# A change to a kernel

A Trainium2 kernel in raw Bass. Each change is traced through the code before it is run; then its result is given, and at the end why.

## The inputs

From the reference program:

~~~python
D_MODEL = 1024
BATCH = 1
SEQ = 128
DEPTH = 2
DEC_BATCH = 1
DEC_SEQ = 512
PAST_LEN = 128
GRID_W = 64
N_EVEN = (DEPTH + 1) // 2
N_ODD = DEPTH // 2
N_MOD = 6
RMS_EPS = 1e-6
ROPE_THETA = 10000.0
NEG_INF = -1e30
Q_BLOCK = 128
CONV_DIM = 512
CONV_W = 3
HEAD_DIM_B = 64
N_HEADS_B = 8
N_KV_B = 2
WINDOW = 128
BAND_BLOCK = 128
EVEN_IN = 3 * CONV_DIM + (N_HEADS_B + 2 * N_KV_B) * HEAD_DIM_B
EVEN_OUT = CONV_DIM + N_HEADS_B * HEAD_DIM_B
N_HEADS_C = 8
Q_LORA = 384
KV_LORA = 256
NOPE_C = 64
ROPE_C = 32
V_DIM_C = 64
MLA_SCALE = (NOPE_C + ROPE_C) ** -0.5
CHUNK = 128
N_GROUPS_D = 4
GROUP_DIM_D = 128
D_D = N_GROUPS_D * GROUP_DIM_D
ODD_IN = Q_LORA + KV_LORA + ROPE_C + 2 * D_D
ODD_OUT = N_HEADS_C * V_DIM_C + D_D
PEER_HEADS = 8
PEER_DK = 256
N_KEYS = 128
N_EXPERTS = N_KEYS * N_KEYS
PEER_TOPK = 16
PEER_BLOCK = 128
kernel_name = "hybrid_diffusion_prefix_step"
~~~

The reference program's inputs, by name, type and shape:

~~~text
x_prompt: float32 [1, 128, 1024]
x_sample: float32 [1, 512, 1024]
cache_attn_k: float32 [1, 1, 128, 2, 64]
cache_attn_v: float32 [1, 1, 128, 2, 64]
cache_mla_ckv: float32 [1, 1, 128, 256]
cache_mla_krope: float32 [1, 1, 128, 32]
c: float32 [1, 1024]
c_ctx: float32 [1024]
w_mod: float32 [2, 1024, 6144]
b_mod: float32 [2, 6144]
g_norm1: float32 [2, 1024]
g_norm2: float32 [2, 1024]
ev_w_in: float32 [1, 1024, 2304]
ev_conv_w: float32 [1, 3, 512]
ev_sink: float32 [1, 8]
ev_w_out: float32 [1, 1024, 1024]
od_w_in: float32 [1, 1024, 1696]
od_g_qnorm: float32 [1, 384]
od_w_uq: float32 [1, 384, 768]
od_g_kvnorm: float32 [1, 256]
od_w_ukv: float32 [1, 256, 1024]
od_g_sgu: float32 [1, 512]
od_w_spatial: float32 [1, 4, 128, 128]
od_b_spatial: float32 [1, 4, 128]
od_w_out: float32 [1, 1024, 1024]
peer_wq: float32 [2, 1024, 2048]
peer_subkeys: float32 [2, 8, 2, 128, 128]
peer_u: float32 [2, 16384, 1024]
peer_v: float32 [2, 16384, 1024]
g_final: float32 [1024]
~~~

## The kernel

This version passes the check below. Parts that the changes do not touch are left out, as marked.

~~~python
import concourse.bass as bass
from concourse import mybir
from contextlib import ExitStack
P = 128
D, KD = 1024, 8
NP_TOK, NL_TOK = 128, 512
T, NT = 640, 5
HALF = 320
NKEY, PICKS = 128, 128
NH = 8
EPS = 1e-6
SCALE_B, SCALE_C = 64.0 ** -0.5, 96.0 ** -0.5
SPLIT, FOUND = 8, 8
GROUP = 4
NEG = -1.0e30
def plan():
    chunks, products = [], []
    def add(layer, kind, n, made=1, size=1024, together=False):
# ... lines 19 to 40 left out
def slots():
    slot, before, loads, had = [], [], [], {}
    start = {l: next(n for n, c in enumerate(CHUNKS) if c[:2] == (l, "u")) for l in range(2)}
    for n, chunk in enumerate(CHUNKS):
        w = (n - start[chunk[0]]) % SPLIT
        last, count = had.get(w, (None, 0))
# ... lines 47 to 56 left out
def build(nc, a):
    F, R, U32, BF = mybir.dt.float32, mybir.dt.float32r, mybir.dt.uint32, mybir.dt.bfloat16
    ALU, ACT, AX = mybir.AluOpType, mybir.ActivationFunctionType, mybir.AxisListType
    ctx = ExitStack()
    with ctx:
# ... lines 62 to 64 left out
        end = [base]
        def at(name, shape, off, dt=F):
            return nc.alloc_sbuf_tensor_at(name, shape, dt, offset=off)
        def sb(name, shape, dt=F):
# ... lines 69 to 73 left out
            off = end[0]
            end[0] += (size + 31) // 32 * 32
            return at(name, shape, off, dt)
        def sem(name):
            return ctx.enter_context(nc.semaphore(name))
        SPOTS = NKEY * P * NL_TOK
        BY_DVE = 10
        FIRST_MOD = 16
        x = sb("x", [P, KD, T])
        act_at = end[0]
# ... lines 84 to 87 left out
        w_lo = at("w_lo", [P, SPLIT, 1024], end[0] - SPLIT * 4096, R)
        ident = sb("ident", [P, P])
        ones = sb("ones", [P, P])
        iota = sb("iota", [P, P])
        iota_b = sb("iota_b", [P, P], BF)
        mask_at = end[0]
        mask = sb("mask", [P, 384])
        perm = sb("perm", [P, P])
        rope_at = end[0]
        rope = sb("rope", [P, 2, NL_TOK])
# ... lines 98 to 102 left out
        sink = sb("sink", [P, NH])
# ... lines 104 to 106 left out
        ss = sb("ss", [P, 8])
        c_cols = sb("c_cols", [P, KD, 2])
        tok = sb("tok", [P, 1])
        tokens, asides = sb("tokens", [P, NT - 1]), sb("asides", [P, NT - 1])
        tmp_at = end[0]
        tmp = sb("tmp", [P, 2, T])
        rstd = sb("rstd", [P, T])
        picks = at("picks", [P, 3, NT, PICKS], tmp_at)
        a_out_at = end[0]
        a_out = sb("a_out", [P, 2, T])
        work = end[0]
        room = base + slab_bytes - work
# ... lines 119 to 127 left out
        vv = at("vv", [P, NT, 512], work + 20480)
# ... lines 129 to 131 left out
        ckv_old = at("ckv_old", [P, 2, P], work + 45568)
        kr = at("kr", [32, T], work + 46592)
        kr_rope = at("kr_rope", [32, 2, NL_TOK], work + 49152)
# ... lines 135 to 141 stand in the diff
        ckv_hi = at("ckv_hi", [P, 2, 768], act_at + 15360, R)
        ckv_lo = at("ckv_lo", [P, 2, 768], act_at + 21504, R)
        k_head = at("k_head", [96, 2, 768], act_at + 27648)
        q_head = at("q_head", [96, 2, T], act_at + 33792)
        c_all = at("c_all", [P, 2, D], work + 54272)
        w_mod = at("w_mod", [P, BY_DVE, D], act_at)
# ... lines 148 to 151 left out
        w_mod_v = [at(f"w_mod_v{i}", [P, D], act_at + 32768 + 4096 * i) for i in range(2)]
        w_mod_u = at("w_mod_u", [P, 4, D], work + 16384)
        unread_u = at("unread_u", [P, 2, D], work + 32768)
        unread = at("unread", [P, D], a_out_at)
        scores = at("scores", [P, NT, 16, NKEY], work)
        subk = at("subk", [P, 16, NKEY], work + 40960)
        cand = at("cand", [P, NH, 16, 16], work + 40960)
# ... lines 159 to 164 stand in the diff
        part_f = at("part_f", [P, NH, 16], work + 53760)
        gate_v = at("gate_v", [P, NT - 1, PICKS], work + 8192)
# ... lines 167 to 173 stand in the diff
        p_los = at("p_los", [P, SPLIT, NL_TOK], act_at + 16384, R)
        found = at("found", [P, FOUND, D], work + 16384)
        total = at("total", [P, D], a_out_at)
        unread_v = at("unread_v", [P, D], tmp_at)
        where = at("where", [P, 2, PICKS], work + 45056)
        where_i = at("where_i", [P, 2, PICKS], rope_at, U32)
        pick_act = at("pick_act", [P, PICKS], rope_at + 1024)
        part_now = at("part_now", [P, 8], rope_at + 1536)
        p_out = [at("p_out0", [P, 512], mask_at), at("p_out1", [P, 512], rope_at + 2048)]
        l_out = [at(f"l_out{i}", [P, NL_TOK], a_out_at + 2048 * i) for i in range(2)]
# ... lines 184 to 188 left out
        aux = [ctx.enter_context(nc.psum_tensor(f"aux{i}", [P, 2, 512], F)) for i in range(2)]
        const_in = sem("const_in")
        const1_in, cache_in, cache1_in = sem("const1_in"), sem("cache_in"), sem("cache1_in")
# ... lines 192 to 202 left out
        mod_v_in = [sem(f"mod_v_in{i}") for i in range(2)]
# ... lines 204 to 208 left out
        h_ready, hi_ready, lo_ready = sem("h_ready"), sem("hi_ready"), sem("lo_ready")
        rope_done, rope_applied = sem("rope_done"), sem("rope_applied")
        s_done, s_read = sem("s_done"), sem("s_read")
# ... lines 212 to 218 stand in the diff
        subk_in = sem("subk_in")
        shifted, exp_done, picks_ready = sem("shifted"), sem("exp_done"), sem("picks_ready")
        zero_ready, zero_out = sem("zero_ready"), [sem(f"zero_out{l}") for l in range(2)]
# ... lines 222 to 235 left out
        MODS_U = 16
        MODS_AT = 14 * SPLIT
        MODS_LATE = 8
        MODS_B, MODS_D, MODS_C = range(16, 26), range(26, 32), range(32, 40)
# ... lines 240 to 249 stand in the diff
        UM = {l: product_at(l, "u") for l in range(2)}
        IN = {l: product_at(l, "in") for l in range(2)}
        DZV = product_at(1, "dzv")
# ... lines 253 to 257 left out
        NUNIT = NT * NH
        OCTETS = PICKS // 8
        FOURS = NKEY // GROUP
        V_BANKS = [(b, h) for b in ("aux1", "aux0", "acc0", "acc1") for h in range(2)]
        ADDS = [("latent", k) for k in range(4)] + [("prompt", k) for k in range(4)] + \
               [(side, k) for k in range(4, KD) for side in ("latent", "prompt")]
# ... lines 264 to 272 left out
        def s_bank(u):
            return aux[0][:, u % 2, :]
# ... lines 275 to 281 left out
        def wait(eng, s, value):
            if not isinstance(value, int) or value > 0:
# ... lines 284 to 288 left out
        def input_by_both(l, c):
            return SPLIT_BOTH * l + c - LATE + 1
        def value_by_both(l, c):
            return SPLIT_BOTH * l + NKEY - LATE + c + 1
        def last_use(n):
# ... lines 294 to 296 left out
            if kind == "u":
                return made_p, NKEY // GROUP * layer + i // GROUP + 1
            return made, past
        def v_bank(dt):
            name, h = V_BANKS[dt]
            return {"aux1": aux[1], "aux0": aux[0], "acc0": acc[0], "acc1": acc[1]}[name][:, h, :]
# ... lines 303 to 320 left out
        def _(sp):
            def load_chunk(n):
                if BEFORE[n] is not None:
                    sp.wait_ge(*last_use(BEFORE[n]))
                sp.dma_start(landing(SLOT[n], CHUNKS[n][3]), source(n)).then_inc(raw_in[SLOT[n]], 16)
            for n in range(2):
                load_chunk(n)
            for n in range(BY_DVE):
                if n < FIRST_MOD - BY_DVE:
                    sp.dma_start(w_mod0[:, n], a["w_mod0"][n]).then_inc(mod_in[BY_DVE + n], 16)
                sp.dma_start(w_mod[:, n], a["w_mod"][0, n]).then_inc(mod_in[n], 16)
            def used(tile):
                return tile + 1 - (FIRST_MOD - BY_DVE)
            for l in range(2):
                for n in range(0 if l else 1, len(CHUNKS)):
                    if CHUNKS[n][0] == l and CHUNKS[n][1] not in ("u", "v"):
                        if n >= 2:
                            load_chunk(n)
                        if l == 0 and n in B_BESIDE:
                            for k in MODS_B[2 * (n - 1):2 * n]:
                                if n > 1:
                                    sp.wait_ge(mod_used, used(k - 2))
                                sp.dma_start(w_mod_b[:, k % 2], a["w_mod"][0, k]).then_inc(mod_b_in[k % 2], 16)
                        if l == 0 and n in D_BESIDE:
                            i = D_BESIDE.index(n)
                            if i == 0:
                                sp.wait_ge(lo_ready, KD)
                            if i >= 2:
                                sp.wait_ge(mod_used, used(MODS_D[i - 2]))
                            sp.dma_start(w_mod_d[i % 2][:], a["w_mod"][0, MODS_D[i]]).then_inc(mod_d_in[i % 2], 16)
                        if l == 0 and n in C_BESIDE:
                            for i in range(*C_BESIDE[n]):
                                if i == 0:
                                    sp.wait_ge(pv_done, NUNIT)
                                    sp.wait_ge(conv_ready, 4)
                                    sp.wait_ge(state_out, 32)
                                if i >= 3:
                                    sp.wait_ge(mod_used, used(MODS_C[i - 3]))
                                sp.dma_start(w_mod_c[:, i % 3], a["w_mod"][0, MODS_C[i]]).then_inc(mod_c_in[i % 3], 16)
                def load_inputs(i, u):
                    if isinstance(i, int) and i == 0:
                        sp.wait_ge(*last_use(BEFORE[UC[l] + u]))
                    else:
                        sp.wait_ge(made_p, FOURS * l + u // GROUP - 1 + 2 * i)
                    sp.dma_start(landing(u), a["u"][l, bass.ds(u + SPLIT * i, 1)].rearrange("o p n -> (o p) n"))\
                      .then_inc(raw_in[u], 16)
                def load_modulation(t):
                    if t >= 4:
                        sp.wait_ge(mod_u_used, t - 3)
                    rows = a["w_mod"][0, 40 + t] if t < MODS_LATE else a["w_mod"][1, t - MODS_LATE]
                    sp.dma_start(w_mod_u[:, t % 4, :], rows).then_inc(mod_u_in[t % 4], 16)
                for u in range(SPLIT):
                    load_inputs(0, u)
                with sp.Fori(1, MODS_AT // SPLIT if l == 0 else BODIES) as i:
                    for u in range(SPLIT):
                        load_inputs(i, u)
                if l == 0:
                    sp.wait_ge(shifted, NT)
# ... lines 379 to 383 left out
                    for t in range(NKEY - MODS_AT + 4, MODS_LATE + MODS_U):
                        load_modulation(t)
                def load_values(c, u):
                    slot = u
                    sp.dma_start(landing(slot), a["v"][l, bass.ds(c, 1)].rearrange("o p n -> (o p) n"))\
                      .then_inc(raw_in[slot], 16)
                def load_ag(c, u):
                    if not (isinstance(c, int) and c < 4):
                        sp.wait_ge(p_lo, NKEY * l + c - 3)
                    for w, rows in enumerate((a["act_s"][l, bass.ds(c, 1), :, P:T], gate_rows[l][bass.ds(c, 1)])):
                        sp.dma_start(ag[:, u % 4, w], rows.rearrange("o p n -> (o p) n")).then_inc(ag_in[u % 4], 16)
                for u in range(GROUP):
                    sp.wait_ge(*last_use(BEFORE[VC[l] + u]))
                    load_values(u, u)
                for t in range(NT - 1):
                    sp.wait_ge(spots_out[t], 16 * PICKS * (l + 1))
                for s in range(2):
                    sp.wait_ge(a_st[s], 16 * (A_ALL[s] * l + SPLIT // 2))
                for u in range(GROUP):
                    load_ag(u, u)
                for u in range(GROUP, SPLIT):
                    sp.wait_ge(*last_use(BEFORE[VC[l] + u]))
# ... lines 406 to 416 stand in the diff
                        sp.wait_ge(v_done, NKEY * l - SPLIT + u + 1 + SPLIT * i)
                        load_values(u + SPLIT * i, u)
                        if l == 0 and u in (0, 4):
                            sp.wait_ge(mod_v_used, 2 * i + u // 4 - 1)
                            sp.dma_start(w_mod_v[u // 4][:], a["w_mod"][1, bass.ds(MODS_U + u // 4 + 2 * i, 1)]
                                         .rearrange("o p n -> (o p) n")).then_inc(mod_v_in[u // 4], 16)
            for k in range(KD):
                sp.wait_ge(y_ready, k + 1)
                sp.dma_start(a["y"][:, k, :], y[:, k, :]).then_inc(y_out, 16)
            sp.wait_ge(y_out, 16 * KD)
            sp.wait_ge(state_out, 16 * 4)
        @block.gpsimd
        def _(pool):
# ... lines 430 to 438 left out
            def split_loop(l):
                first = UC[l]
                with pool.Fori(0, LATE // SPLIT) as i:
# ... lines 442 to 482 left out
            for l in range(2):
                if l:
                    pool.wait_ge(mod_v_used, 48 - MODS_U)
# ... lines 486 to 495 left out
        def _(pe):
# ... lines 497 to 660 left out
            def out_and_route(l):
# ... lines 662 to 665 left out
                def keys(i):
# ... lines 667 to 670 left out
                    if n >= 2:
                        pe.wait_ge(sc_read, n - 1)
# ... lines 673 to 682 left out
            def experts(l):
# ... lines 684 to 703 left out
                def four_chunks(c, i, far, split, split_value):
                    for j in range(GROUP + 1):
                        if j < GROUP:
# ... lines 707 to 709 left out
                        else:
                            steps = prompt_steps(c // GROUP + far // GROUP * i, c % SPLIT, c // GROUP % 2)
                        for _ in steps:
# ... lines 713 to 717 left out
                def early(i):
                    for c in (0, GROUP):
                        four_chunks(c, i, SPLIT, lo_done, by_pool)
                def late(i):
                    for c in (LATE, LATE + GROUP):
# ... lines 723 to 726 left out
                with pe.Fori(1, LATE // SPLIT) as i:
                    early(i)
                with pe.Fori(0, (NKEY - LATE) // SPLIT) as i:
# ... lines 730 to 739 left out
                def values(i, first=False, past=SPLIT):
                    for u in range(past):
                        chunk_ready(i, u)
                        for dt in range(KD):
                            if first and u == 0 and dt == 0:
                                pe.wait_ge(sc_read, 16 * (l + 1))
# ... lines 746 to 752 left out
                values(0, first=True)
                with pe.Fori(1, BODIES - 1) as i:
                    values(i)
                values(BODIES - 1, past=GROUP)
                for u in range(GROUP, SPLIT):
                    chunk_ready(BODIES - 1, u)
                for dt in range(KD):
                    for u in range(GROUP, SPLIT):
# ... lines 761 to 786 left out
            pe.wait_ge(const1_in, 16 * N_CONST1)
            for t in range(NT):
                pe.wait_ge(vv_ready, t + 1)
# ... lines 790 to 798 stand in the diff
            pe.matmul(aux[1][0:32, 1, :], perm[0:32, 96:128], kr[:, NP_TOK:T],
                      start=True, stop=True).then_inc(rope_done, 1)
            pe.wait_ge(lat_lo, 5)
# ... lines 802 to 805 left out
            flat0 = [b[:].rearrange("p a n -> p (a n)") for b in (aux[0], acc[0])]
            flat1 = aux[1][:].rearrange("p a n -> p (a n)")
            def head_product(h, which):
# ... lines 809 to 816 left out
                for half in range(2):
                    mm = linear(acc[1][0:width, half, 0:cols], w, width, kt, hi, lo,
                                slice(half * cols, (half + 1) * cols), off)
                mm.then_inc(made, 1)
            def head_turn(h):
                has_taken(pe, HEAD + 2 * h)
                pe.matmul(acc[1][0:96, 0, :], perm[0:96, 0:96], q_head[:, h % 2, NP_TOK:T],
# ... lines 824 to 844 left out
            for v in range(NUNIT):
                h, b = divmod(v, NT)
                if h + 1 < NH:
# ... lines 848 to 872 left out
        def _(act):
            act.dma_start(c_cols[:], a["c_cols"]).then_inc(c_cols_in, 16)
            act.dma_start(c_all[:], a["c_all"]).then_inc(c_in, 16)
            act.dma_start(ones[:], a["ones"]).then_inc(ones_in, 16)
# ... lines 877 to 881 left out
            for dst, name in ((b_mod, "b_mod"), (g_norm, "g_norm"), (ident, "ident"), (iota, "iota"),
                              (mask, "mask"), (perm, "perm0"), (rope, "rope0"),
                              (sink, "sink"), (conv_w, "conv_w"), (g_small, "g_small")):
                act.dma_start(dst[:], a[name]).then_inc(const_in, 16)
# ... lines 886 to 902 left out
            def high(n):
                l, row = n // 2, (0, 3)[n % 2]
                for k in range(KD):
                    act.wait_ge(h_ready, KD * n + k + 1)
                    for c, cols in ((0, slice(0, P)), (1, slice(P, T))):
                        h = tmp[:, k % 2, cols]
# ... lines 909 to 911 left out
                    act.activation(a_hi[:, k, :], tmp[:, k % 2, :], ACT.Copy).then_inc(hi_ready, 1)
# ... lines 913 to 945 left out
            def store_zeros(l, n):
                if n == 0:
                    act.wait_ge(zero_ready, l + 1)
                keys = slice(NKEY // ZEROS * n, NKEY // ZEROS * (n + 1))
                act.dma_start(gate_rows[l][keys].rearrange("e p t -> p e t"),
                              zeros[l][:].unsqueeze(1).to_broadcast([P, NKEY // ZEROS, NL_TOK]))\
                   .then_inc(zero_out[l], 16)
            for u in range(NUNIT + 4):
                if u % 2 == 0 and u // 2 < ZEROS:
                    store_zeros(0, u // 2)
                if 3 <= u < NUNIT + 3:
# ... lines 957 to 961 left out
                    act.activation(pt_sb[:, v % 2, 0:n], aux[1][:, 0, 0:n], ACT.Copy).then_inc(pt_ready, 1)
                if u >= 4:
                    v = u - 4
                    j, s, b = UNITS0[v]
                    rows = slice(64 * s, 64 * s + 64)
                    act.wait_ge(pv_done, v + 1)
                    act.activation(y[rows, 4 + j, b * P:(b + 1) * P], aux[1][rows, 1, 0:P], ACT.Copy)\
                       .then_inc(pv_read, 1)
                if conv_done(u - 3) is not None:
# ... lines 971 to 978 left out
                if u in MIXED_AT:
                    k = MIXED_AT.index(u)
# ... lines 981 to 985 left out
            def out_and_route(l):
                act.wait_ge(pv_read, NUNIT * (l + 1))
                act.dma_start(subk[:], a["subk"][l]).then_inc(subk_in, 16)
# ... lines 989 to 995 stand in the diff
                if l == 0:
                    act.wait_ge(mod_used, MODS_D.stop - (FIRST_MOD - BY_DVE))
# ... lines 998 to 1001 left out
                for i in range(16):
# ... lines 1003 to 1005 left out
                    take(m, halves(tmp[:, i % 2, :]), feature(m))
            def experts(l):
# ... lines 1008 to 1015 left out
                def prompt(g, k):
                    act.wait_ge(made_p, FOURS * l + g + 1)
                    if not (isinstance(g, int) and g < 2 and l == 0):
# ... lines 1019 to 1025 left out
                def group(g, i, splits):
                    for j in range(GROUP):
                        c = GROUP * g + j
                        m0 = UM[l] + c
                        activation(c % 2, m0, m0 + 1 + SPLIT * i, A_ALL[c % 2] * l + c // 2 + 4 * i,
                                   m0 // 2 + 1 + 4 * i, SPLIT * i + c)
                        if splits:
                            for k in ((), (0,), (1,), (2, 3))[j]:
                                high_u(GROUP * (g + 1) + k, i)
                    prompt(g + 2 * i, g % 2)
                def exponentials(n):
                    act.wait_ge(shifted, NT * l + n + 1)
                    gate_in = picks[:, 2, ROUTED[n], :]
                    act.activation(gate_in, gate_in, ACT.Exp).then_inc(exp_done, 1)
                def bodies(first, past):
# ... lines 1041 to 1051 stand in the diff
                group(30, 0, True)
                def high_v(i, u):
                    slot = u
                    act.wait_ge(raw_in[slot], 16 * LOADS[VC[l] + u] + 16 * i)
                    act.activation(w_hi[:, slot, :], landing(slot), ACT.Copy).then_inc(hi_v, 1)
                def high_p(i, u):
                    n = NKEY * l + u + SPLIT * i
                    act.wait_ge(p_made, n + 1)
                    if isinstance(i, int) and i == 0:
# ... lines 1061 to 1064 left out
                for c in range(NKEY - GROUP, NKEY):
# ... lines 1066 to 1080 left out
                        high_v(i, u)
            out_and_route(0)
            experts(0)
# ... lines 1084 to 1091 stand in the diff
            high(2)
            for i in range(3):
                m, n = DZV + i, min(2, NT - 2 * i)
                take(m, vv[:, 2 * i:2 * i + n, :], acc[m % 2][:, 0:n, :], ACT.Gelu_apprx_tanh)
# ... lines 1096 to 1098 left out
            for t in range(NT):
                if t:
                    act.wait_ge(ss_ready, t)
                act.activation(rstd[:, 0:512], vv[:, t, :], ACT.Square, accum_out=ss[:, t:t + 1])\
# ... lines 1103 to 1147 left out
            flat0 = [b[:].rearrange("p a n -> p (a n)") for b in (aux[0], acc[0])]
            flat1 = aux[1][:].rearrange("p a n -> p (a n)")
# ... lines 1150 to 1156 left out
            for u in range(NUNIT + 2):
                if u >= 2:
# ... lines 1159 to 1161 left out
                    rows = slice(64 * (h % 2), 64 * (h % 2) + 64)
                    if h + 1 < NH and b in (0, 2):
# ... lines 1164 to 1184 left out
        def _(dve):
            steps = [0]
            def note(ins):
                ins.then_inc(dve_step, 1)
                steps[0] += 1
            def settle():
                dve.wait_ge(dve_step, steps[0])
            def step(ins):
                note(ins)
                settle()
# ... lines 1195 to 1202 left out
            def add_square(k):
# ... lines 1204 to 1207 left out
                dve.tensor_tensor(rstd[:], rstd[:], tmp[:, q % 2, :], ALU.add).then_inc(sq_used, 1)
# ... lines 1209 to 1219 left out
            def add_to_x(k, l, row, banks, free):
                parts = [(slice(0, P), banks[0][:, 0:P], 0), (slice(P, HALF), banks[0][:, P:HALF], 1),
                         (slice(HALF, T), banks[1][:, 0:HALF], 1)]
                for i, (cols, src, c) in enumerate(parts):
                    ins = dve.scalar_tensor_tensor(x[:, k, cols], src, mod[:, l, KD * row + k, c:c + 1],
# ... lines 1225 to 1282 left out
            def conv_in(j):
# ... lines 1284 to 1289 left out
                note(dve.tensor_tensor(u_pad[:, 1:129], bank[:, 0, 0:P], gate_c[:, 0:P], ALU.mult))
                note(dve.tensor_tensor(u_pad[:, 131:323], bank[:, 0, P:HALF], gate_c[:, P:HALF], ALU.mult))
# ... lines 1292 to 1299 left out
            def conv_out(j):
                has_taken(dve, IN[0] + 6 + 3 * j)
                note(dve.tensor_tensor(y[:, j, 0:P], y[:, j, 0:P], conv[:, 0:P], ALU.mult))
# ... lines 1303 to 1307 left out
            for u in range(NUNIT + 3):
                if u - 2 in MIXED_AT:
                    low_part(MIXED_AT.index(u - 2), 1)
# ... lines 1311 to 1318 left out
                if u < NUNIT:
# ... lines 1320 to 1325 left out
                    if b > 0:
                        note(ins)
                        skip = P * (local(b)[0] - b)
                        ins = dve.scalar_tensor_tensor(s_sb[:, u % 4, P:n], s_bank(u)[:, P:n], SCALE_B,
# ... lines 1330 to 1332 left out
                    step(dve.reduce_max(st[:, 0:1], s_sb[:, u % 4, 0:n], AX.X))
                    dve.tensor_scalar(st[:, 1:2], st[:, 0:1], sink[:, hd:hd + 1], -1.0, ALU.max, ALU.mult)\
                       .then_inc(neg_ready, 1)
                for after, piece in enumerate((conv_in, conv_sum, conv_out)):
                    c = conv_done(u - 4 - after)
                    if c is not None and c % 3 == 2:
                        piece(c // 3)
                if u in D_AT:
                    i = D_AT.index(u)
                    modulate_next(MODS_D[i], w_mod_d[i % 2][:], mod_d_in[i % 2], i // 2 + 1)
            def out_and_route(l):
# ... lines 1344 to 1367 left out
                for i in range(16):
                    n = 16 * l + i
                    dve.wait_ge(sc_done, n + 1)
# ... lines 1371 to 1377 stand in the diff
                    for h in range(heads):
                        note(dve.max(values[:, h, r], data(h)))
                    settle()
                    spend()
                    for h in range(heads):
                        note(dve.max_index(indices[:, h, r], values[:, h, r], data(h)))
                    settle()
                    spend()
                    if half == 0:
                        for h in range(heads):
                            note(dve.match_replace(data(h), values[:, h, r], data(h), NEG))
                        settle()
                        spend()
            def low_u(l, c):
                dve.wait_ge(hi_v, input_by_both(l, c))
                dve.tensor_tensor(w_lo[:, c % SPLIT, :], landing(c % SPLIT), w_hi[:, c % SPLIT, :].bitcast(F),
# ... lines 1394 to 1400 stand in the diff
                        lows[0] += 1
                def spend(us):
                    if spent[0] is not None:
# ... lines 1404 to 1424 stand in the diff
                        step(dve.tensor_tensor(cand[:], cand[:],
                                               side[1][:, :, s, :].unsqueeze(2).to_broadcast(four), ALU.mult))
                        step(dve.tensor_reduce(picks[:, s, t, :].rearrange("p (h k) -> p h k", h=NH), cand[:],
                                               AX.X, ALU.add))
                        spend(4.6)
                    gate = picks[:, 2, t, :].rearrange("p (h k) -> p h k", h=NH)
# ... lines 1431 to 1439 stand in the diff
                    step(dve.tensor_reduce(sums, every, AX.X, ALU.add))
                    step(dve.reciprocal(sums, sums))
                    step(dve.tensor_tensor(every, every, sums.unsqueeze(2).to_broadcast([P, NH, 16]), ALU.mult))
                def place_gates(t):
                    share(t)
                    expert, gate, total = some[:], picks[:, 2, t, :], gate_v[:, t - 1, :]
                    note(dve.tensor_copy(total, gate))
                    note(dve.memset(repeated[:], 0.0))
                    step(dve.scalar_tensor_tensor(expert, picks[:, 1, t, :], float(P), picks[:, 0, t, :],
                                                  ALU.mult, ALU.add))
                    spend(1.5)
                    for h in range(1, NH):
# ... lines 1452 to 1466 stand in the diff
                    step(dve.tensor_scalar(aside[:], iota[:], asides[:, t - 1:t], None, ALU.add))
                    step(dve.tensor_tensor(aside[:], aside[:], spot[:], ALU.subtract))
                    step(dve.tensor_tensor(aside[:], aside[:], repeated[:], ALU.mult))
                    step(dve.tensor_tensor(spot[:], spot[:], aside[:], ALU.add))
                    dve.tensor_copy(spot_i[:, t - 1, :], spot[:]).then_inc(spots_ready, 1)
# ... lines 1472 to 1482 stand in the diff
                place_gates(4)
                share(0)
# ... lines 1485 to 1493 left out
                for c in range(lows[0], NKEY):
# ... lines 1495 to 1497 left out
                if l == 0:
                    for t in range(NKEY - MODS_AT, MODS_LATE + MODS_U):
                        modulate_u(t)
                    dve.wait_ge(mod_u_used, MODS_LATE + MODS_U)
# ... lines 1502 to 1508 left out
            def experts(l):
# ... lines 1510 to 1519 left out
                def modulate_v(i, s):
                    dve.wait_ge(mod_v_in[s], 16 + 16 * i)
                    for c in range(2):
                        wait(dve, mod_v_sum, 2 * s + c + 4 * i)
                        dve.tensor_tensor_reduce(out=unread_v[:], in0=w_mod_v[s][:], in1=c_all[:, c, :], scale=1.0,
                                                 scalar=0.0, op0=ALU.mult, op1=ALU.add,
                                                 accum_out=mod_v[:, s, c:c + 1]).then_inc(mod_v_sum, 1)
                    dve.wait_ge(mod_v_sum, 2 * s + 2 + 4 * i)
                    dve.tensor_copy(mod[:, 1, bass.ds(MODS_U + s + 2 * i, 1), :], mod_v[:, s:s + 1, :])\
                       .then_inc(mod_v_used, 1)
# ... lines 1530 to 1534 left out
                def parts(q, half):
                    dve.wait_ge(act_in[half], 64 * (OCTETS * l + 1) + 64 * q)
                    cols = slice(4 * half, 4 * half + 4)
                    dve.tensor_tensor(part_now[:, cols], pick_act[:, bass.ds(8 * q + 4 * half, 4)],
                                      picks[:, 2, 0, bass.ds(8 * q + 4 * half, 4)], ALU.mult)\
                       .then_inc(part_ready, 1)
                    dve.wait_ge(part_ready, 2 * OCTETS * l + half + 1 + 2 * q)
                def add_row(q, half, j, first=False):
                    k = PICKS * l + 4 * half + j + SPLIT * q
                    u = 4 * half + j
# ... lines 1545 to 1548 left out
                           .then_inc(added, 1)
                    else:
                        dve.scalar_tensor_tensor(total[:], found[:, u, :], part_now[:, u:u + 1], total[:],
# ... lines 1552 to 1559 stand in the diff
                        add_row(q, half, u % 4, first and u % 4 == 0)
                    low_p(i, u)
                    if not (isinstance(i, int) and i == 0):
# ... lines 1563 to 1567 left out
                def body(i):
                    for u in range(SPLIT):
                        half = (u // 4 + 1) % 2
                        chunk(i, u, i - 1 if half else i, half)
# ... lines 1572 to 1582 left out
                for n, (side, k) in enumerate(ADDS):
                    if side == "latent":
# ... lines 1585 to 1588 left out
                        cols, src, c = slice(P, T), v_bank(k), 1
                    else:
                        dve.wait_ge(total_turned, l + 1)
                        cols, src, c = slice(0, P), v_bank(k // 4)[:, k % 4 * P:(k % 4 + 1) * P], 0
                    dve.scalar_tensor_tensor(x[:, k, cols], src, mod[:, l, 40 + k, c:c + 1], x[:, k, cols],
                                             ALU.mult, ALU.add).then_inc(v_taken, 1)
                    if side == "prompt" and k >= 2:
                        add_square(k - 1)
                dve.wait_ge(v_taken, 16 * (l + 1))
                if l == 0:
                    dve.wait_ge(mod_v_used, 48 - MODS_U)
# ... lines 1600 to 1610 left out
            dve.wait_ge(const1_in, 16 * N_CONST1)
            for t in range(NT):
                dve.scalar_tensor_tensor(vv[:, t, :], vv[:, t, :], ss[:, t:t + 1], g_sgu[:], ALU.mult, ALU.mult)\
                   .then_inc(vv_ready, 1)
# ... lines 1615 to 1618 left out
                                             ALU.mult, ALU.mult).then_inc(lat_norm, 1)
                dve.wait_ge(lat_norm, first + tiles)
            for c in range(2):
# ... lines 1622 to 1630 stand in the diff
                    [(t[:, k, 0:P], slice(0, P)), (ckv_old[:, k, :], slice(P, 2 * P)),
                     (t[:, k, P:T], slice(2 * P, 768))]
                for src, cols in parts:
                    ins = dve.tensor_tensor(lo[:, k, cols], src, hi[:, k, cols].bitcast(F), ALU.subtract)
                    if cols.stop < parts[-1][1].stop:
                        note(ins)
                ins.then_inc(lat_lo, 1)
            dve.wait_ge(cache1_in, 16 * 4)
            rotate(5, kr[:, NP_TOK:T], aux[1][0:32, 1, :], kr_rope, 32)
            for i in range(2):
                note(dve.tensor_copy(k_head[64:96, i, 0:P], kr[:, 0:P]))
                ins = dve.tensor_copy(k_head[64:96, i, 2 * P:768], kr[:, P:T])
                if i == 0:
                    note(ins)
            ins.then_inc(kr_ready, 1)
            flat0 = [b[:].rearrange("p a n -> p (a n)") for b in (aux[0], acc[0])]
            def turn_head(h):
                rotate(6 + h, q_head[:, h % 2, NP_TOK:T], acc[1][0:96, 0, :], rope[0:96], 96)
            turn_head(0)
            for u in range(NUNIT + 2):
                if u >= 2:
# ... lines 1652 to 1658 left out
                    if h + 1 < NH and b == 1:
                        turn_head(h + 1)
                if u < NUNIT:
                    n, st = (P if u % NT == 0 else T), stat[:, u % 2, :]
                    dve.wait_ge(s_done, NUNIT + u + 1)
                    step(dve.reduce_max(st[:, 0:1], flat0[u % 2][:, 0:n], AX.X))
# ... lines 1665 to 1672 left out
def constants():
    import numpy as np
    f = np.float32
    out = {"ident": np.eye(P, dtype=f), "ones": np.ones((P, P), f),
           "iota": np.tile(np.arange(NKEY, dtype=f), (P, 1))}
    q, k = np.arange(P)[:, None], np.arange(3 * P)[None, :]
    out["mask"] = np.where(np.abs(k - P - q) <= P, 0.0, NEG).astype(f)
# ... lines 1680 to 1693 left out
    rope1, perm1 = np.zeros((P, 2, NL_TOK), f), np.zeros((P, P), f)
    rope1[0:64, 0] = 1.0
    rope1[64:96, 0], rope1[64:96, 1] = cos, sin
    perm1[64:96, 64:96] = swap(32)
    perm1[0:32, 96:128] = swap(32)
    out["rope1"], out["perm1"] = rope1, perm1
    out["rope_k"] = np.stack([cos, sin], axis=1)
    return {n: np.ascontiguousarray(v, dtype=f) for n, v in out.items()}
def layout(i):
# ... lines 1703 to 1713 left out
    o["w_mod"] = i["w_mod"].transpose(0, 2, 1).reshape(2, 48, P, D)
    o["w_mod0"] = chunks(i["w_mod"][0][:, 10 * P:16 * P])
# ... lines 1716 to 1751 left out
def kernel(**inputs):
# ... lines 1753 to 1759 left out
    data = layout({n: _np.asarray(v) for n, v in inputs.items()})
# ... lines 1761 to 1777 left out
~~~

## The check

Each version is built for the chip and then run in the instruction-level simulator with its race detector on. The run must end, and the outputs must be finite and agree with the reference within bounds. A version can fail by a data race, a semaphore race, a deadlock, NaN or inf, wrong values, a read of memory that it has not written, or a refusal by the build. The simulator fills memory that was never written with NaN and refuses most reads of bytes that still belong to an earlier tile.

## Change 1, to the kernel above

~~~diff
--- before.py
+++ after.py
@@ -135,7 +135,7 @@
         p_sb = at("p_sb", [P, 2, T], work + 46592)
         pt1 = at("pt1", [P, T], work + 51712)
         ws_t = at("ws_t", [P, 4, P], work)
-        b_s = at("b_s", [1, 4, P], work + 2048)
+        b_s = at("b_s", [P, 4, P], work + 2048)
         g_sgu = at("g_sgu", [P, 512], work + 4096)
         cq_hi = at("cq_hi", [P, 3, T], act_at, R)
         cq_lo = at("cq_lo", [P, 3, T], act_at + 7680, R)
@@ -159,6 +159,10 @@
         top_v = at("top_v", [P, 16, 16], work + 49152)
         top_i = at("top_i", [P, 16, 16], work + 50176, U32)
         top_f = at("top_f", [P, 16, 16], work + 51200)
+        tops = {1: (top_v, top_i), 2: (at("top_v2", [P, 16, 16], a_out_at + 4096), at("top_i2", [P, 16, 16], work + 53248, U32)),
+                3: (at("top_v3", [P, 16, 16], rope_at), at("top_i3", [P, 16, 16], rope_at + 1024, U32))}
+        cand_1 = at("cand_1", [P, 16, 16], rope_at + 2048)
+        part_1 = at("part_i1", [P, NH, 16], work + 49152, U32), at("part_f1", [P, NH, 16], work + 49664)
         best = at("best", [P, NH, 16], work + 52224)
         place = at("place", [P, NH, 16], work + 52736, U32)
         part_i = at("part_i", [P, NH, 16], work + 53248, U32)
@@ -167,7 +171,7 @@
         spot_i = at("spot_i", [P, NT - 1, PICKS], work + 10240, U32)
         spot, repeated = at("spot", [P, PICKS], work + 49152), at("repeated", [P, PICKS], work + 49664)
         aside, some = at("aside", [P, PICKS], work + 50176), at("some", [P, PICKS], work + 50688)
-        same, same_g = at("same", [P, 16 * 112], work + 40960), at("same_g", [P, 16 * 112], work + 16384)
+        same = at("same", [P, 16 * 112], work + 40960)
         zeros = [at(f"zeros{l}", [P, NL_TOK], work + (34368, 54272)[l]) for l in range(2)]
         ag = at("ag", [P, 4, 2, NL_TOK], work)
         p_his = at("p_his", [P, SPLIT, NL_TOK], act_at, R)
@@ -212,7 +216,7 @@
         neg_ready, e_ready, p_ready = sem("neg_ready"), sem("e_ready"), sem("p_ready")
         pt_done, pt_ready, pv_done, pv_read = sem("pt_done"), sem("pt_ready"), sem("pv_done"), sem("pv_read")
         state_out = sem("state_out")
-        mix_done, mix_read, vv_ready = sem("mix_done"), sem("mix_read"), sem("vv_ready")
+        mix_done, mix_read, vv_ready, gated = sem("mix_done"), sem("mix_read"), sem("vv_ready"), sem("gated")
         conv_ready, ss_ready, ss_inv, ss_root = sem("conv_ready"), sem("ss_ready"), sem("ss_inv"), sem("ss_root")
         lat_norm, lat_hi, lat_lo, kr_ready = sem("lat_norm"), sem("lat_hi"), sem("lat_lo"), sem("kr_ready")
         sc_done, sc_read = sem("sc_done"), sem("sc_read")
@@ -240,10 +244,10 @@
         B_BESIDE, D_BESIDE = range(1, 6), (8, 9, 11, 12, 14, 16)
         C_BESIDE = {25: (0, 5), 26: (5, 6), 27: (6, 7), 28: (7, 8)}
         D_AT = (4, 10, 12, 19, 21, 28)
-        LATE = 24
+        LATE = 16
         SPLIT_BOTH = NKEY - LATE + NKEY
         ROUTED = (1, 2, 3, 4, 0)
-        EXP_AT = (12, 24, 40, 56, 72)
+        EXP_AT = (4, 24, 48, 64, 80)
         ZEROS = 16
         OUT = {l: product_at(l, "out") for l in range(2)}
         WQ = {l: product_at(l, "wq") for l in range(2)}
@@ -406,11 +410,11 @@
                     load_values(u, u)
                 for s in range(2):
                     sp.wait_ge(a_st[s], 16 * A_ALL[s] * (l + 1))
-                if l == 0:
-                    for u in range(2):
-                        sp.dma_start(w_mod_v[u][:], a["w_mod"][1, MODS_U + u]).then_inc(mod_v_in[u], 16)
                 for u in range(GROUP, SPLIT):
                     load_ag(u, u)
+                    if l == 0 and u < GROUP + 2:
+                        sp.dma_start(w_mod_v[u - GROUP][:], a["w_mod"][1, MODS_U + u - GROUP])\
+                          .then_inc(mod_v_in[u - GROUP], 16)
                 with sp.Fori(1, BODIES) as i:
                     for u in range(SPLIT):
                         load_ag(u + SPLIT * i, u)
@@ -790,9 +794,8 @@
                 if t >= 2:
                     pe.wait_ge(mix_read, t - 1)
                 for g in range(4):
-                    out = aux[1][:, t % 2, g * P:(g + 1) * P]
-                    pe.matmul(out, vv[:, t, g * P:(g + 1) * P], ws_t[:, g, :], start=True, stop=False)
-                    mm = pe.matmul(out, ones[0:1, :], b_s[:, g, :], start=False, stop=True)
+                    mm = pe.matmul(aux[1][:, t % 2, g * P:(g + 1) * P], vv[:, t, g * P:(g + 1) * P], ws_t[:, g, :],
+                                   start=True, stop=True)
                 mm.then_inc(mix_done, 1)
             pe.wait_ge(mix_read, NT)
             has_taken(pe, IN[1] + 5)
@@ -989,7 +992,7 @@
                 if l == 0:
                     act.wait_ge(conv_ready, 4)
                 else:
-                    act.wait_ge(mix_read, NT)
+                    act.wait_ge(gated, NT)
                 act.wait_ge(made, OUT[l])
                 for k in range(0 if l else KD - 1, KD):
                     act.activation(a_hi[:, k, :], y[:, k, :], ACT.Copy).then_inc(hi_ready, 1)
@@ -1041,11 +1044,11 @@
                     with act.Fori(0, past - first) as i:
                         for g in (2 * first, 2 * first + 1):
                             group(g, i, True)
-                for g in range(3):
+                for g in range(EXP_AT[0] // GROUP):
                     group(g, 0, False)
                 exponentials(0)
-                for g in range(3, 6):
-                    group(g, 0, g == 5)
+                for g in range(EXP_AT[0] // GROUP, EXP_AT[1] // GROUP):
+                    group(g, 0, g + 1 >= LATE // GROUP)
                 for n in range(1, NT):
                     exponentials(n)
                     bodies(EXP_AT[n] // SPLIT, EXP_AT[n + 1] // SPLIT if n < NT - 1 else BODIES - 1)
@@ -1084,8 +1087,9 @@
             def x_complete(l):
                 return lambda k: act.wait_ge(v_taken, 16 * l + ADDS.index(("prompt", k)) + 1)
             squares(x, complete=x_complete(0))
-            for dst, name in ((perm, "perm1"), (rope, "rope1"), (ws_t, "ws_t"), (b_s, "b_s"), (g_sgu, "g_sgu")):
+            for dst, name in ((perm, "perm1"), (rope, "rope1"), (ws_t, "ws_t"), (g_sgu, "g_sgu")):
                 act.dma_start(dst[:], a[name]).then_inc(const1_in, 16)
+            act.dma_start(b_s[:], a["b_s"].to_broadcast([P, 4, P])).then_inc(const1_in, 16)
             root()
             for n in range(4):
                 store_zeros(1, n)
@@ -1371,7 +1375,33 @@
                     note(dve.tensor_copy(scores[:, 0:4, i, :],
                                          aux[n % 2][:, 0, :].rearrange("p (t k) -> p t k", t=4)))
                     dve.tensor_copy(scores[:, 4, i, :], aux[n % 2][:, 1, 0:P]).then_inc(sc_read, 1)
-                dve.wait_ge(sc_read, 16 * (l + 1))
+                    dve.wait_ge(sc_read, n + 1)
+                    first_level(i)
+                    if i % 2:
+                        second_level_1(i // 2)
+            def first_level(i):
+                for half in range(2):
+                    r = slice(8 * half, 8 * half + 8)
+                    for t, (values, _) in tops.items():
+                        note(dve.max(values[:, i, r], scores[:, t, i, :]))
+                    settle()
+                    for t, (values, indices) in tops.items():
+                        note(dve.max_index(indices[:, i, r], values[:, i, r], scores[:, t, i, :]))
+                    settle()
+                    if half == 0:
+                        for t, (values, _) in tops.items():
+                            note(dve.match_replace(scores[:, t, i, :], values[:, i, r], scores[:, t, i, :], NEG))
+                        settle()
+            def second_level_1(h):
+                step(dve.tensor_tensor(cand_1[:], top_v[:, 2 * h, :].unsqueeze(2).to_broadcast([P, 16, 16]),
+                                       top_v[:, 2 * h + 1, :].unsqueeze(1).to_broadcast([P, 16, 16]), ALU.add))
+                pairs = cand_1[:].rearrange("p i j -> p (i j)")
+                for half in range(2):
+                    r = slice(8 * half, 8 * half + 8)
+                    step(dve.max(best[:, h, r], pairs))
+                    step(dve.max_index(place[:, h, r], best[:, h, r], pairs))
+                    if half == 0:
+                        step(dve.match_replace(pairs, best[:, h, r], pairs, NEG))
             def top16(heads, values, indices, data, spend):
                 for half in range(2):
                     r = slice(8 * half, 8 * half + 8)
@@ -1394,7 +1424,7 @@
                                   ALU.subtract).then_inc(lo_v, 1)
             def route(l):
                 four = [P, NH, 16, 16]
-                lows, spent = [LATE], [None]
+                lows, spent, routed = [LATE], [None], [0]
                 def lows_to(past):
                     while lows[0] < past:
                         low_u(l, lows[0])
@@ -1404,21 +1434,27 @@
                         spent[0] += us
                         while spent[0] > 5.3:
                             spent[0] -= 5.3
-                            lows_to(min(lows[0] + 1, NKEY))
+                            with_high = EXP_AT[routed[0]] + GROUP if routed[0] < NT else NKEY
+                            lows_to(min(lows[0] + 1, with_high))
                 def route_tile(t):
-                    def data(h):
-                        return scores[:, t, h, :]
-                    top16(16, top_v, top_i, data, lambda: spend(3.9))
-                    step(dve.tensor_copy(top_f[:], top_i[:]))
-                    side = [v[:].rearrange("p (h s) k -> p h s k", s=2) for v in (top_v, top_f)]
-                    step(dve.tensor_tensor(cand[:], side[0][:, :, 0, :].unsqueeze(3).to_broadcast(four),
-                                           side[0][:, :, 1, :].unsqueeze(2).to_broadcast(four), ALU.add))
-                    spend(2.5)
-                    top16(NH, best, place, lambda h: cand[:, h].rearrange("p i j -> p (i j)"), lambda: spend(3.1))
+                    values, indices = tops.get(t, (top_v, top_i))
+                    if t not in tops:
+                        top16(16, values, indices, lambda h: scores[:, t, h, :], lambda: spend(3.9))
+                    step(dve.tensor_copy(top_f[:], indices[:]))
+                    side = [v[:].rearrange("p (h s) k -> p h s k", s=2) for v in (values, top_f)]
+                    if t != 1:
+                        step(dve.tensor_tensor(cand[:], side[0][:, :, 0, :].unsqueeze(3).to_broadcast(four),
+                                               side[0][:, :, 1, :].unsqueeze(2).to_broadcast(four), ALU.add))
+                        if spent[0] is None:
+                            spent[0] = 0.0
+                        spend(2.5)
+                        top16(NH, best, place, lambda h: cand[:, h].rearrange("p i j -> p (i j)"),
+                              lambda: spend(3.1))
+                    part_of = part_1 if t == 1 else (part_i, part_f)
                     for s, (amount, op) in enumerate(((4, ALU.logical_shift_right), (15, ALU.bitwise_and))):
-                        step(dve.tensor_scalar(part_i[:], place[:], amount, None, op))
-                        step(dve.tensor_copy(part_f[:], part_i[:]))
-                        step(dve.tensor_tensor(cand[:], part_f[:].unsqueeze(3).to_broadcast(four),
+                        step(dve.tensor_scalar(part_of[0][:], place[:], amount, None, op))
+                        step(dve.tensor_copy(part_of[1][:], part_of[0][:]))
+                        step(dve.tensor_tensor(cand[:], part_of[1][:].unsqueeze(3).to_broadcast(four),
                                                iota[:, 0:16].unsqueeze(1).unsqueeze(1).to_broadcast(four),
                                                ALU.is_equal))
                         spend(3.1)
@@ -1431,9 +1467,10 @@
                     dve.tensor_tensor(gate, best[:], best[:, :, 0:1].to_broadcast([P, NH, 16]),
                                       ALU.subtract).then_inc(shifted, 1)
                     dve.wait_ge(shifted, NT * l + ROUTED.index(t) + 1)
+                    routed[0] += 1
                     spend(0.3)
                 def share(t):
-                    lows_to(EXP_AT[ROUTED.index(t)])
+                    lows_to(EXP_AT[ROUTED.index(t)] + GROUP if t != ROUTED[0] else LATE)
                     dve.wait_ge(exp_done, NT * l + ROUTED.index(t) + 1)
                     every = picks[:, 2, t, :].rearrange("p (h k) -> p h k", h=NH)
                     sums = best[:, :, 0]
@@ -1452,15 +1489,14 @@
                         n = 16 * h
                         k, pairs, cost = slice(n, n + 16), [P, 16, n], 0.28 * h + 0.2
                         eq = same[:, 0:16 * n].rearrange("p (k j) -> p k j", k=16)
-                        eq_g = same_g[:, 0:16 * n].rearrange("p (k j) -> p k j", k=16)
                         step(dve.tensor_tensor(eq, expert[:, k].unsqueeze(2).to_broadcast(pairs),
                                                expert[:, 0:n].unsqueeze(1).to_broadcast(pairs), ALU.is_equal))
                         spend(cost)
-                        note(dve.tensor_tensor(eq_g, eq, gate[:, 0:n].unsqueeze(1).to_broadcast(pairs), ALU.mult))
                         step(dve.tensor_reduce(spot[:, 0:n], eq.rearrange("p k j -> p j k"), AX.X, ALU.max))
+                        step(dve.tensor_tensor(eq, eq, gate[:, 0:n].unsqueeze(1).to_broadcast(pairs), ALU.mult))
                         spend(2 * cost)
                         note(dve.tensor_tensor(repeated[:, 0:n], repeated[:, 0:n], spot[:, 0:n], ALU.max))
-                        step(dve.tensor_reduce(aside[:, 0:16], eq_g, AX.X, ALU.add))
+                        step(dve.tensor_reduce(aside[:, 0:16], eq, AX.X, ALU.add))
                         step(dve.tensor_tensor(total[:, k], total[:, k], aside[:, 0:16], ALU.add))
                         spend(cost + 0.4)
                     note(dve.tensor_scalar(spot[:], expert, float(NL_TOK), tokens[:, t - 1:t], ALU.mult, ALU.add))
@@ -1472,11 +1508,10 @@
                     dve.wait_ge(spots_ready, (NT - 1) * l + t)
                     spend(1.5)
                 route_tile(1)
+                place_gates(1)
                 route_tile(2)
-                place_gates(1)
-                spent[0] = 0.0
+                place_gates(2)
                 route_tile(3)
-                place_gates(2)
                 route_tile(4)
                 place_gates(3)
                 route_tile(0)
@@ -1552,8 +1587,8 @@
                                                  ALU.mult, ALU.add).then_inc(added, 1)
                 def chunk(i, u, q=None, half=0, first=False):
                     form(i, u)
-                    if l == 0 and u in (3, 7):
-                        modulate_v(i, u // 4)
+                    if l == 0 and u in ((6, 7) if isinstance(i, int) and i == 0 else (3, 7)):
+                        modulate_v(i, 1 if u == 7 else 0)
                     if q is not None:
                         if u % 4 == 0:
                             parts(q, half)
@@ -1622,9 +1657,11 @@
                 has_taken(dve, IN[1] + 8 + c)
             for n in range(NT):
                 dve.wait_ge(mix_done, n + 1)
-                part = y[:, 4:8, n * P:(n + 1) * P]
-                dve.tensor_tensor(part, part, aux[1][:, n % 2, :].rearrange("p (g t) -> p g t", g=4), ALU.mult)\
+                part, mixed = y[:, 4:8, n * P:(n + 1) * P], tmp[:, n % 2, 0:512].rearrange("p (g t) -> p g t", g=4)
+                dve.tensor_tensor(mixed, aux[1][:, n % 2, :].rearrange("p (g t) -> p g t", g=4), b_s[:], ALU.add)\
                    .then_inc(mix_read, 1)
+                dve.wait_ge(mix_read, n + 1)
+                dve.tensor_tensor(part, part, mixed, ALU.mult).then_inc(gated, 1)
                 t, hi, lo, k = (cq, cq_hi, cq_lo, n) if n < 3 else (ckv, ckv_hi, ckv_lo, n - 3)
                 dve.wait_ge(lat_hi, n + 1)
                 parts = [(t[:, k, :], slice(0, T))] if n < 3 else \
~~~

### Trace

1. Hunks in order.
 - `b_s` grows from 1 to 128 partitions at work+2048.
 - `tops`, `cand_1` and `part_1` are new views over a_out, rope and work.
 - `same_g` goes.
 - Semaphore `gated` is new.
 - `LATE` goes 24→16, and `EXP_AT` becomes (4, 24, 48, 64, 80).
 - SP moves the first two `w_mod_v` loads behind `load_ag(4)` and `load_ag(5)`.
 - PE drops the bias matmul in `mix`.
 - ACT waits on `gated`, splits groups by the new constants, and broadcasts `b_s`.
 - DVE runs `first_level` and `second_level_1` inside the key loop.
 - `route`, `share` and `place_gates` are reordered, and the low parts get a cap.
 - `eq` is reused in place; `modulate_v` of trip 0 moves to u=6 and 7.
 - The mix goes through `tmp` and `b_s`.

2. Mix arithmetic and space. The old matmul of `ones[0:1, :]` and `b_s[:, g, :]` added b_s[g, col] to every row. The new `b_s` holds that row on every partition, so `ALU.add` gives the same sum. `b_s` takes 4·128·4 = 2048 bytes, 2048..4096, and ends where `g_sgu` starts. The writer is the ACT DMA. The list falls from 5 to 4 names plus one DMA, so `const1_in` still receives five increments there, and DVE has `dve.wait_ge(const1_in, 16 * N_CONST1)` earlier. The add reads one PSUM operand, which the Trainium skill's PSUM page allows VectorE. Closed.

3. Does moving `mix_read` to the add release anything early? PE at t=2 waits `mix_read` 1; by then bank 0 has been read by the add, and the multiply no longer touches PSUM. The multiply waits `mix_read` n+1 before reading `mixed`. At n=2 the add rewrites `tmp` slot 0, after n=1's `mix_read` wait; that increment belongs to an instruction issued after n=0's multiply. The printed reader of the finished y, ACT's `a_hi` copy, now waits `gated` NT = 5, on the multiply itself. Closed.

4. Who else holds `tmp` during the mix? ACT's `high(2)` and the squares precede the products and `rstd`; the latent normalisation is waited for by `dve.wait_ge(lat_norm, first + tiles)` before the loop. ACT lines 1103–1147 are left out. No printed access overlaps.

5. First-level storage. Each top buffer is 16·16·4 = 1024 bytes.
 - `top_v2`: a_out 4096..5120. `l_out` ends at 4096 and `a_out` is 5120 long.
 - `top_v3`, `top_i3`, `cand_1`: rope 0..1024, 1024..2048, 2048..3072, of 4096.
 - `top_i2`: work 53248..54272, exactly `part_i` and `part_f`.
 - `subk` stays at 40960..49152, below all the work buffers used in the loop.
 Does `part_i` destroy `top_i2`? In `route_tile(2)`, `step(dve.tensor_copy(top_f[:], indices[:]))` completes before `part_i` is written, and tile 1 uses `part_1` instead. `part_1` covers 49152..50176, tile 1's `top_v`; after `second_level_1` tile 1 no longer reads `top_v`, since `side[0]` is used only under `if t != 1`. Closed.

6. `cand_1` overlaps `p_out[1]` at rope_at+2048. Could ACT write p_out1 while DVE still searches pairs? `group(g)` ends with `prompt(g + 2 * i, g % 2)`. With EXP_AT[0] = 4 only group 0 precedes `exponentials(0)`, and it uses index 0 at mask. Group 1 follows `act.wait_ge(shifted, NT * l + 1)`, met by `route_tile(1)` after all eight pair searches. Closed by that wait.

7. First trips of the key search. i=0: the copies carry `sc_read`, DVE waits n+1, then `max`, settle, `max_index`, settle, `match_replace`, settle, `max`, `max_index`. Odd i calls `second_level_1(i // 2)`: i=1 gives head 0 from rows 0 and 1, i=15 gives head 7 from 14 and 15. `scores` of tiles 1..3 are altered, but `route_tile` skips `top16` for them; tiles 4 and 0 are intact. The VectorE read-after-write hazard on the Vector page is met by the settles. Both functions are siblings of `out_and_route`, hence defined when it is called.

8. `place_gates(1)` now precedes `route_tile(2)`. It writes `gate_v` and `spot_i`, 8192..12288, inside tile 1's scores (8192..16384), already consumed. The old `same_g` at 16384 would have struck tile 2, and it is gone. `same` uses the dead `cand`; `spot` to `some` end at 51200, below `best` and clear of `top_i2`. `share` uses best[:, :, 0] only after `shifted`. Closed.

9. In-place `eq`: the max into `spot` is a `step`, then the product with `gate`, also a `step`, then the sum. Same values as with `same_g`.

10. LATE = 16 counts. Pool runs 2 trips; PE early runs i=1, late runs 112/8 = 14 trips. ACT splits when g+1 >= 4: g=3 gives highs 16..19, g=4 20..23, g=5 24..27. Bodies then run 3..6, 6..8, 8..10, 10..15, covering groups 6..29, and `group(30, 0, True)` gives 124..127. `lows` start at 16 and `input_by_both` gives 1 for c=16. Highs and lows per layer are 112, and with 128 values SPLIT_BOTH = 240 agrees.

11. Can DVE ask for a high that ACT makes only after the next exponential? `route_tile(1)` and `place_gates(1)` run with `spent` None, and `share(1)` calls `lows_to(16)`: none. `route_tile(2)` has routed=1, cap 28: highs to 27 come from group 5, before `exponentials(1)`. `share(2)` also asks 28. `route_tile(3)`: cap 52, groups to 11 give 51. `route_tile(4)`: cap 68, group 15 gives 67. `route_tile(0)`: cap 84, group 19 gives 83. `routed` rises only after `shifted` has been waited for, so `place_gates(3)` at cap 84 finds `exponentials(3)` already released. High c comes after activations below c, which need only lows below c: no cycle.

12. `w_mod_v`. `load_ag(4)` waits `p_lo` 1 and `load_ag(5)` waits 2, on chunks before u=6. The first loop trip waits `mod_v_used` 1 at u=0, which DVE gives at u=6; `ag` 6 and 7 are loaded before the loop. s=0 comes first, matching the sums (0,1 then 2,3). With a loop register the test falls to (3, 7). The place starts at act_at+32768, where `p_los` ends; the `a_st` waits still precede it. Closed.

13. Forecast: no printed fault. The riskiest new access is `cand_1` over `p_out[1]`, closed by the `shifted` wait before group 1. The remaining doubt is early use of a_out and work 49152..54272, whose earlier users are partly left out. A pass is expected.

Verdict before the run: it passes the check (chance of passing: 77 in 100).

### Result

The version passed the check. It also gave the right result on a Trainium2 chip.

## Why change 1 passed

A near version read memory that it had not written, or went out of bounds:

~~~text
RuntimeError: Attempt to read data for sbuf tensor top_v2_124 (id: 82) accessed memory that's potentially conflicting with
  - picks_78 (line 67, 
~~~

From that version to this one:

~~~diff
--- before.py
+++ after.py
@@ -111,5 +111,4 @@
         tmp_at = end[0]
         tmp = sb("tmp", [P, 2, T])
-        rstd_at = end[0]
         rstd = sb("rstd", [P, T])
         picks = at("picks", [P, 3, NT, PICKS], tmp_at)
@@ -161,7 +160,8 @@
         top_i = at("top_i", [P, 16, 16], work + 50176, U32)
         top_f = at("top_f", [P, 16, 16], work + 51200)
-        tops = {1: (top_v, top_i), 2: (at("top_v2", [P, 16, 16], rstd_at), at("top_i2", [P, 16, 16], rstd_at + 1024, U32)),
+        tops = {1: (top_v, top_i), 2: (at("top_v2", [P, 16, 16], a_out_at + 4096), at("top_i2", [P, 16, 16], work + 53248, U32)),
                 3: (at("top_v3", [P, 16, 16], rope_at), at("top_i3", [P, 16, 16], rope_at + 1024, U32))}
         cand_1 = at("cand_1", [P, 16, 16], rope_at + 2048)
+        part_1 = at("part_i1", [P, NH, 16], work + 49152, U32), at("part_f1", [P, NH, 16], work + 49664)
         best = at("best", [P, NH, 16], work + 52224)
         place = at("place", [P, NH, 16], work + 52736, U32)
@@ -1451,8 +1451,9 @@
                         top16(NH, best, place, lambda h: cand[:, h].rearrange("p i j -> p (i j)"),
                               lambda: spend(3.1))
+                    part_of = part_1 if t == 1 else (part_i, part_f)
                     for s, (amount, op) in enumerate(((4, ALU.logical_shift_right), (15, ALU.bitwise_and))):
-                        step(dve.tensor_scalar(part_i[:], place[:], amount, None, op))
-                        step(dve.tensor_copy(part_f[:], part_i[:]))
-                        step(dve.tensor_tensor(cand[:], part_f[:].unsqueeze(3).to_broadcast(four),
+                        step(dve.tensor_scalar(part_of[0][:], place[:], amount, None, op))
+                        step(dve.tensor_copy(part_of[1][:], part_of[0][:]))
+                        step(dve.tensor_tensor(cand[:], part_of[1][:].unsqueeze(3).to_broadcast(four),
                                                iota[:, 0:16].unsqueeze(1).unsqueeze(1).to_broadcast(four),
                                                ALU.is_equal))
~~~

The riskiest spot is where the early results of tile 2 wait while tile 1 is routed. `picks` starts at `tmp_at` and takes 3·5·128·4 = 7680 bytes, exactly `tmp` (5120) plus `rstd` (2560), so `rstd` is its third plane, the gates.

The near version put `top_v2` on `rstd_at`: bytes 5120 to 6144 of `picks`, the gates of tiles 0 and 1. `first_level` fills it during the key loop; then `route_tile(1)` writes `picks[:, 2, 1, :]`, bytes 5632 to 6144, before `route_tile(2)` reads `values`. The message names `top_v2` and `picks`; that the failing read is the `cand` addition of `route_tile(2)` is likely.

The passing version puts `top_v2` at `a_out_at + 4096` to 5120, behind `l_out`, and `top_i2` at work+53248 to 54272. That is exactly `part_i` plus `part_f`, so `part_of = part_1 if t == 1 else (part_i, part_f)` is needed: tile 1 uses 49152 to 50176, its own `top_v`, which `if t != 1` leaves unread. For tile 2, `top_f` is copied before `part_i` is written.

The rule, that bytes must stay untouched from first write to last read, comes from the code and the message. No chip run of the near version is shown.

The trace in hindsight. The forecast was right. Step 5 decided it: it placed `top_v2` at 4096 to 5120, and closed the `top_i2` overlap by `part_1` and by the order of `top_f`. Its remark that `subk` lies "below all the work buffers used in the loop" is false: `scores`, which the loop writes, lies below `subk`, at work 0 to 40960. The two do not overlap.

Step 7 is false in "the copies carry `sc_read`": only the copy of tile 4 does; the copy of tiles 0 to 3 has `note`. The wait is on the later copy of the same engine.

Step 8's "would have struck tile 2" is false as a danger: `same_g`, 16384 to 23552, would have covered tile 2's scores, but `first_level` had used them up and `route_tile(2)` reads `tops`.

Step 4, and step 13's doubt over earlier users, rest on left-out lines; the pass settles them for the simulator.

To carry over. When results are computed earlier and parked over other buffers, list every write to those bytes, under every alias, between the parking and the last read, including the per-tile outputs and scratch of tiles handled first.
